# A change to a kernel

A Trainium2 kernel in raw Bass. Each change is traced through the code before it is run; then its result is given, and at the end why.

## The inputs

From the reference program:

~~~python
D_MODEL = 1024
BATCH = 1
SEQ = 512
DEPTH = 1
GRID_W = 64
CTX_LEN = 256
M_HEADS = 8
M_QK_DIM = 64
M_V_DIM = 128
M_QK = M_HEADS * M_QK_DIM
M_V = M_HEADS * M_V_DIM
M_CHUNK = 64
H_HEADS = 8
H_K_DIM = 128
H_V_DIM = 128
H_K = H_HEADS * H_K_DIM
H_V = H_HEADS * H_V_DIM
H_CHUNK = 16
FFN_HIDDEN = 2816
N_MOD = 9
EPS = 1e-6
PROJ_SIZES = (M_QK, M_QK, M_V, M_V, 2 * M_HEADS, 2 * M_HEADS,
              H_K, 2 * H_K, H_V, H_V, D_MODEL, D_MODEL)
ATTN_HEADS = 8
KV_HEADS = 2
HEAD_DIM = 64
Q_PER_KV = ATTN_HEADS // KV_HEADS
ATTN_WIDTH = ATTN_HEADS * HEAD_DIM
KV_WIDTH = KV_HEADS * HEAD_DIM
SSM_WIDTH = D_MODEL - ATTN_WIDTH
SSM_GROUP = 16
SSM_GROUPS = SSM_WIDTH // SSM_GROUP
SSM_STATE = 64
CMP_BLOCK = 32
CMP_STRIDE = 16
CMP_HIDDEN = 256
SEL_BLOCK = 64
SEL_TOPN = 16
WINDOW = 512
Q_BLOCK = 128
FORCE_SCORE = 1.0e4
ROPE_THETA = 10000.0
FFN_DIM = 2816
CONV_WIDTH = 3
NORM_EPS = 1e-6
IN_WIDTH = ATTN_WIDTH + 6 * KV_WIDTH + 3 * ATTN_HEADS + SSM_WIDTH
def setup_inputs(seed=0):
    out = dict(first_inputs(seed))
    for name, value in second_inputs(seed + 1).items():
        if name != "x":
            out[name + "_2"] = value
    return out
def setup_inputs(seed=0):
    import zlib
    import numpy as np
    out = dict(_drawn_inputs(seed))
    spreads = {}
    factors = {'lam_re_2': 200.0,
     'lam_im_2': 32.24,
     'log_step_2': 38.008,
     'b_re_2': 36.68,
     'b_im_2': 38.072,
     'c_re_2': 37.624,
     'c_im_2': 37.152}
    for name, (base, spread) in spreads.items():
        noise = np.random.default_rng([zlib.crc32(name.encode()), seed]).standard_normal(out[name].shape)
        drawn = base * np.exp(spread * noise) if base else spread * noise
        out[name] = jnp.asarray(drawn.astype(out[name].dtype))
    for name, factor in factors.items():
        out[name] = (out[name] * factor).astype(out[name].dtype)
    return out
~~~

## The kernel

This version passes the check below. Parts that the changes do not touch are left out, as marked.

~~~python
import math
from contextlib import ExitStack
import numpy as np
import concourse.bass as bass
from concourse import mybir
F32 = mybir.dt.float32
FR = mybir.dt.float32r
U8 = mybir.dt.uint8
ALU = mybir.AluOpType
ACT = mybir.ActivationFunctionType
AX = mybir.AxisListType
D = 1024
KT = 8
TL = 512
TC = 256
# ... lines 16 to 133 left out
    out["wmq"] = tiles(seg[0], 256)
    out["wmk"] = tiles(seg[1], 256)
    out["wmv"] = tiles(seg[2], 256)
# ... lines 137 to 142 left out
    out["wgate"] = tiles(wg, 128)
# ... lines 144 to 173 left out
    vec = {
        "cc": np.stack([f["c"][0].reshape(8, 128).T, f["c_ctx"].reshape(8, 128).T], 2).reshape(128, 16),
        "c2": cols(f["c_2"][0]),
        "ada_b": cols(f["ada_b"][0]), "ada2_b": cols(f["b_ada_2"][0]),
        "g_ffn1": cols(f["ffn1_norm"][0]), "g_mix": cols(f["mix_norm"][0]),
        "g_ffn2": cols(f["ffn2_norm"][0]), "g_fin": cols(f["final_norm"]),
# ... lines 180 to 203 left out
    def of(self, *event):
        self.n += self.by
        if self.value.setdefault(event, self.n) != self.n:
            raise ValueError(f"{event} happens twice")
        return self.sem, self.by
    def at(self, *event):
        return self, self.value.get(event, 0)
# ... lines 211 to 218 left out
    def wait_ge(self, signal, value):
        if self.counting:
            return
        if value <= 0:
            raise ValueError(f"no such event of {signal.value}")
        if self.met.get(id(signal), 0) < value:
            self.met[id(signal)] = value
            self.e.wait_ge(signal.sem, value)
class Ring:
    def __init__(self, bufs):
        self.bufs, self.of = list(bufs), {}
# ... lines 230 to 232 left out
    def take(self, w, *key):
        i, events = self.free.pop(0)
        for signal, *event in events:
            w.wait_ge(*signal.at(*event))
        self.of[key] = i
        return self.bufs[i]
    def give(self, key, *events):
        self.free.append((self.of[key], events))
    def __call__(self, *key):
        return self.bufs[self.of.get(key, 0)]
def mm(e, out, l, r, st, sp):
    return e.matmul(out, l, r, start=st, stop=sp)
# ... lines 245 to 259 left out
def build(nc, dr, out_dram, ctx):
    signals, rings = [], []
    def sig(name, by=1):
        signals.append(Signal(ctx.enter_context(nc.semaphore(name)), by))
        return signals[-1]
# ... lines 265 to 271 left out
    def al(name, n, dt=F32):
        c = nc.sbuf_tensor(f"{name}{count[0]}", [128, n], dt)
        count[0] += 1
        t = c.__enter__()
        held.append(c)
        return t[:, :]
# ... lines 278 to 284 left out
    def rows(ap, k):
        return ap.rearrange("p (k t) -> p k t", k=k)
# ... lines 287 to 289 left out
    X = al("x", KT * TL)
# ... lines 291 to 298 left out
    def vec(n):
        o, c = VOFF[n]
        return VECS[:, o:o + c]
# ... lines 302 to 316 left out
    lb, olb, mx, e0, e1 = [sm(16).rearrange("p (d h) -> p d h", d=2) for _ in range(5)]
# ... lines 318 to 320 left out
    def m1(i, c=0):
        return modv[:, 8 * i:8 * i + 8, c]
# ... lines 323 to 342 left out
    XM, XMC = al("xm", KT * TL), al("xmc", KT * TC)
    xm, xmc = rows(XM, KT), rows(XMC, KT)
# ... lines 345 to 349 left out
    XP = al("xp", KT * TL)
    xp = rows(XP, KT)
# ... lines 352 to 355 left out
    DD = [{n: al("dd", w) for n, w in (("qi", 512), ("kn", 768), ("S", 512), ("dc", 4))} for _ in range(2)]
    AT = [al("at", 512) for _ in range(2)]
# ... lines 358 to 366 stand in the diff
    VM = al("vm", 6 * 1032)
    vm = VM.rearrange("p (i h c) -> p i h c", i=6, h=8)
    GR4 = al("gr", 4 * 768)
    G, LFs, Bq, gr = [GR4[:, 768 * i:768 * i + 768] for i in range(4)]
# ... lines 371 to 383 stand in the diff
    BR2, BK = XC[:, 0:1024], XC[:, 1024:1536]
    DN = [sm(2) for _ in range(2)]
# ... lines 386 to 405 left out
    tab5 = nc.dram_tensor("s5_tables", (16, 128, 1280), F32, kind="Internal").ap()
    back_to(base)
    bn = [al("t", 512) for _ in range(3)]
    XM2 = al("xm", KT * TL)
# ... lines 410 to 443 left out
    CW = [al("cw", 1024).rearrange("p (m i c) -> p m i c", m=2, i=4) for _ in range(2)]
# ... lines 445 to 458 left out
    banks = ring([p[:, :] for p in PS])
# ... lines 460 to 476 left out
    def weight(key):
        i = slots.of.get((key,), 0)
        return slots.bufs[i][:, 0:key[2]], landed[i].at(key)
    def load(e, w, key, *done):
        ap = slots.take(w, key)
        e.dma_start(ap[:, 0:key[2]], dr[key[0]][key[1]][:, 0:key[2]]).then_inc(*landed[slots.of[(key,)]].of(key))
        slots.give((key,), *done)
    def sp_start(e, w):
        e.dma_start(VECS, dr["vec"]).then_inc(*ld.of("vec"))
        e.dma_start(CSTS, dr["cst"]).then_inc(*ld.of("cst"))
        e.dma_start(X, dr["x"]).then_inc(*xld.of("x"))
# ... lines 488 to 496 left out
    def pool_start(e, w):
        ap, there = weight(("m8", 0, 896))
        w.wait_ge(*there)
# ... lines 500 to 502 left out
    def act_square(e, w, name, src, T, k, sq, gain=1.0):
        e.activation(sq[k], src[:, k, :], ACT.Square, scale=gain).then_inc(*statA.of(name, k))
# ... lines 505 to 511 left out
    def pe_squares(e, w, name, T, n_k, sq, free=None):
# ... lines 513 to 516 left out
        mm(e, b[:, 0:T], ones128, sq[n_k - 1], False, True).then_inc(*statP.of(name))
        banks.give((name,), free or (statA, name, "ln"))
    def act_rsqrt(e, w, name, src, T, width, rs):
        e.activation(rs[:, 0:T], src[:, 0:T], ACT.Ln, scale=1.0 / width, bias=eps).then_inc(*statA.of(name, "ln"))
# ... lines 521 to 549 left out
    def pe_start(e, w):
# ... lines 551 to 554 left out
        for u in range(8):
            ap, there = weight(("ada", u, 2048))
            wv = rows(ap, KT)
# ... lines 558 to 648 left out
    def dve_mv(e, w, n):
# ... lines 650 to 652 left out
        ap, there = weight((name, u, 2048))
        wv = rows(ap, KT)
# ... lines 655 to 703 left out
    def split_hi(e, w, key, half_):
        ap, there = weight(key)
# ... lines 706 to 708 left out
    def split_lo(e, w, key, half_):
        ap, there = weight(key)
# ... lines 711 to 735 left out
    def act_norm3(e, w, parts, ybuf):
        for i, ((name, src, T, gain, shift, rs, hi, lo), k) in enumerate(norm_seq(parts)):
            w.wait_ge(*nuV.at(name, k))
            e.activation(hi[:, k, :], ybuf[i % 3][:, 0:T], ACT.Identity,
                         bias=shift[:, k:k + 1]).then_inc(*nhA.of(name, k))
# ... lines 741 to 753 left out
        for x, name, src, T, sq, gain, free in F.more["then"]:
            dve_square(e, w, name, T, m, sq)
    def pe_then(e, w, F):
        for x, name, src, T, sq, gain, free in F.more["then"]:
# ... lines 758 to 761 left out
        for key in keys[0:2]:
# ... lines 763 to 773 left out
    def act_ffn(e, w, F):
        hh_, hl_ = F.hid
        for i, (kind, n, q, j, key) in enumerate(F.tiles):
# ... lines 777 to 788 left out
            for x, (xh, xl, T) in enumerate(F.xs):
# ... lines 790 to 795 left out
                else:
                    cw, cb = F.more["conv"]
                    zb, ub = F.more["bufs"]
                    for y in range(2):
# ... lines 800 to 805 left out
                        e.activation(u, b, ACT.Identity, scale=cw[:, 2, f:f + 1],
                                     bias=cb[:, f:f + 1]).then_inc(*convA.of(j, y, "u"))
# ... lines 808 to 821 left out
    def dve_ffn(e, w, F):
# ... lines 823 to 830 left out
        for i, (kind, n, q, j, key) in enumerate(F.tiles):
# ... lines 832 to 858 left out
            else:
                for m in (2 * q, 2 * q + 1):
# ... lines 861 to 865 left out
                    for x, (xh, xl, T) in enumerate(F.xs):
                        dst, g = F.more["into"][x]
# ... lines 868 to 879 left out
        for kind, n, q, j, key in F.tiles:
# ... lines 881 to 898 left out
    def pe_ffn(e, w, F):
# ... lines 900 to 911 left out
        for x, (xh, xl, T) in enumerate(F.xs):
# ... lines 913 to 925 left out
        for i, (kind, n, q, j, key) in enumerate(F.tiles):
# ... lines 927 to 931 left out
            for y in range(2):
# ... lines 933 to 951 left out
                if kind == "in":
                    step(calls[i][y])
            if kind == "in" and F.more.get("tables"):
                pe_tables(e, w, j)
            if kind == "out":
# ... lines 957 to 959 left out
    F1 = Ffn("f1", "f1i", "f1o", GR1, [(*f1_x, TL), (*f1_c, TC)], f1_hid, gate="swiglu", half=f1_half, sil=sil1,
             into=[(xv, h1l), (xcv, h1c)], norm=("x", "c"), lead=1, mv=True,
             then=[(0, "mx", xv, TL, Q1X, None, None), (1, "mc", xcv, TC, Q1C, None, None)])
    f1_parts = [("x", xv, TL, a1l, m1(0), RSL, *f1_x), ("c", xcv, TC, a1c, m1(0, 1), RSC, *f1_c)]
# ... lines 964 to 977 left out
    def pe_ffn1(e, w):
        banks.take(w, "mod")
# ... lines 980 to 986 stand in the diff
        for k in range(n_k):
            e.scalar_tensor_tensor(out=dst[:, k, :], in0=src[:, k, :], scalar=gain[:, k:k + 1], in1=rs, op0=ALU.mult,
                                   op1=ALU.mult).then_inc(*done.of(name, k))
    def act_shift(e, w, name, n_k, shift, dst, scaled, done):
        for k in range(n_k):
            w.wait_ge(*scaled.at(name, k))
            e.activation(dst[:, k, :], dst[:, k, :], ACT.Identity, bias=shift[:, k:k + 1]).then_inc(*done.of(name, k))
    def columns(xrow, xcol, k):
        return xrow[:, k, :].rearrange("p (r c) -> p c r", c=64), xcol[:, k, :].rearrange("p (c r) -> p c r", r=8)
    def act_mix(e, w):
        w.wait_ge(*statP.at("mx"))
# ... lines 998 to 1018 stand in the diff
        out += [("prep", 0, n) for n in range(LEAD)]
        for h in range(8):
            for i in range(14):
# ... lines 1022 to 1044 stand in the diff
    vP, vV = sig("hg_v_pe"), sig("hg_v_dve")
    rG, rA, eV = sig("hg_log_pool"), sig("hg_exp_act"), sig("hg_fac_dve")
    pP, tV = sig("hg_prod_pe"), sig("hg_tile_dve")
# ... lines 1048 to 1050 left out
    FILL = [("whf", 0, "l", "b0", 0), ("whf", 0, "l", "b0", 1), ("whf", 0, "c", "b0", 2), ("whf", 1, "l", "b1", 0),
            ("whf", 1, "l", "b1", 1), ("whf", 1, "c", "b1", 2), ("whqg", 0, "l", "q", 0), ("whqg", 0, "l", "q", 1),
            ("whqg", 1, "l", "gs", 0), ("whqg", 1, "l", "gs", 1)]
    def sp_hgrn(e, w):
        def get(name, i):
            key = (name, i, 2048)
            ap = slots.take(w, key)
            e.dma_start(ap, dr[name][i]).then_inc(*landed[slots.of[(key,)]].of(key))
        w.wait_ge(*end1[0].at(*end1[1:]))
# ... lines 1060 to 1065 stand in the diff
            if item == "fill":
                h, p = a
                if p == 0 and h:
                    get("whf", h)
                    get("whqg", h)
# ... lines 1071 to 1074 left out
            elif item == "v":
                u, i = a
                if i == 0 and u:
# ... lines 1078 to 1089 stand in the diff
                hf = LEVELS[n]
                nb = 512 // (2 * hf)
                N = 7 * h + n
                rq, rk = factor_views(RB[N % 2][:, 0:512], hf), factor_views(RB[N % 2][:, 512:1024], hf)
                if N >= 2:
                    w.wait_ge(*eV.at(*divmod(N - 2, 7), "k", 1))
                for j in range(2):
# ... lines 1097 to 1099 left out
                    mid = b4[:, :, kh, ri:ri + 1].to_broadcast([128, nb, hf])
# ... lines 1101 to 1103 left out
            elif item == "state" and a[2] == 0:
# ... lines 1105 to 1113 left out
                e.tensor_tensor(sv4, bv[:, :, last:last + 1].to_broadcast([128, 4, 128]), bv,
                                ALU.subtract).then_inc(*sG.of(h, j, "l"))
                e.tensor_tensor(KS[:, 512:768], b[:, cl:cl + 1].to_broadcast([128, 256]), b[:, 512:768],
                                ALU.subtract).then_inc(*sG.of(h, j, "c"))
    def act_hgrn(e, w):
        for item, *a in HG:
            if item == "fill":
                h, p = a
                name, half_, which, dst, part = FILL[p]
# ... lines 1123 to 1125 left out
                bias = {"b0": vec("hb_f")[:, h:h + 1], "b1": vec("hb_f")[:, h + 8:h + 9], "q": vec("hb_q")[:, h:h + 1],
                        "gs": vec("hb_g")[:, h:h + 1]}[dst]
                o, T = (0, 512) if which == "l" else (512, 256)
                w.wait_ge(*fP.at(h, dst, which))
# ... lines 1130 to 1134 left out
                e.activation(z[dst][:, o:o + T], banks("fill", h, dst, which)[:, 0:T], ACT.Identity,
                             bias=bias).then_inc(*fA.of(h, dst, which))
# ... lines 1137 to 1151 left out
                for j in range(2):
                    e.activation(z[f"b{j}"], z[f"b{j}"], ACT.Ln, scale=olb[:, j, h:h + 1],
                                 bias=lb[:, j, h:h + 1]).then_inc(*fA.of(h, "ln", j))
# ... lines 1155 to 1160 left out
            elif item == "state":
# ... lines 1162 to 1171 left out
                elif s == 1:
                    w.wait_ge(*stP.at(h, j, "t1"))
                    e.activation(d["kn"][:, 0:512], banks("t1", h, j), ACT.Copy).then_inc(*stA.of(h, j, "k1"))
                    w.wait_ge(*stP.at(h, j, "t2"))
                    e.activation(d["kn"][:, 512:768], banks("t2", h, j)[:, 0:256], ACT.Copy).then_inc(*stA.of(h, j, "k2"))
            elif item == "out":
# ... lines 1178 to 1182 left out
                else:
                    w.wait_ge(*oP.at(h, "m"))
                    e.activation(SB[0], banks("m", h), ACT.Ln, scale=1.0 / 128, bias=eps).then_inc(*oA.of(h, "ln"))
                    w.wait_ge(*oA.at(h, "ln"))
                    e.activation(SB[0], SB[0], ACT.Exp, scale=-0.5).then_inc(*oA.of(h, "exp"))
    def dve_hgrn(e, w):
        for item, *a in HG:
# ... lines 1190 to 1216 left out
            elif item == "prep":
# ... lines 1218 to 1221 left out
                r, E = RB[N % 2], EB[N % 3]
# ... lines 1223 to 1225 left out
                if N >= 3:
                    w.wait_ge(*pP.at(*divmod(N - 3, 7)))
                e.tensor_tensor(E[:, 0:512], r[:, 0:512], z["q"], ALU.mult).then_inc(*eV.of(h, n, "q"))
# ... lines 1229 to 1234 stand in the diff
                w.wait_ge(*(tV.at("s", h, n - 1) if n else tV.at("d", h)))
                e.copy_predicated(rows(AT[h % 2], 4), m8v[:, n, :].unsqueeze(1).to_broadcast([128, 4, 128]),
                                  rows(banks("prod", h, n), 4)).then_inc(*tV.of("s", h, n))
            elif item == "diag":
# ... lines 1239 to 1242 left out
                e.tensor_tensor(rows(AT[h % 2], 4), rows(banks("diag", h), 4),
                                ident.unsqueeze(1).to_broadcast([128, 4, 128]), ALU.mult).then_inc(*tV.of("d", h))
# ... lines 1245 to 1272 left out
                e.tensor_tensor(hh[:, h, :].rearrange("p (r c) -> p r c", c=64),
                                SB[1].rearrange("p (c r) -> p r c", r=8),
                                HD[h % 2]["gs"].rearrange("p (c r) -> p r c", r=8), ALU.mult).then_inc(*oV.of(h, "t"))
# ... lines 1276 to 1284 stand in the diff
                name, half_, which, dst, part = FILL[p]
                ap, there = weight((name, h, 2048))
                wv = rows(ap, KT)
                src, T = (xp, 512) if which == "l" else (xmc, 256)
                w.wait_ge(*there)
                if part != 1:
# ... lines 1291 to 1296 stand in the diff
                    banks.give(("fill", h, dst, which), (fA, h, dst, which))
            elif item == "v":
                u, i = a
                ap, there = weight(("whv", u, 2048))
                wv = rows(ap, KT)
                l, c = (xp, 128 * i) if i < 4 else (xmc, 128 * (i - 4))
                w.wait_ge(*there)
                b = banks.take(w, "v", u, i)
                for k in range(KT):
# ... lines 1306 to 1311 stand in the diff
                b = banks.take(w, "prod", h, n)
                w.wait_ge(*eV.at(h, n, "k", 1))
                for c in range(4):
# ... lines 1315 to 1355 left out
            elif item == "out":
# ... lines 1357 to 1368 left out
                else:
                    b = banks.take(w, "m", h)
                    w.wait_ge(*oA.at(h, "sq"))
                    mm(e, b, ones128, SB[0], True, True).then_inc(*oP.of(h, "m"))
                    banks.give(("m", h), (oA, h, "ln"))
                    banks.give(("o", h), (oV, h, "u"))
# ... lines 1375 to 1396 stand in the diff
        w.wait_ge(*gtA.at("exp"))
        e.activation(LFs, LFs, ACT.Ln, bias=1.0).then_inc(*gtA.of("ln"))
        logs(e)
        for j in range(2):
            R = slice(32 * j, 32 * j + 32)
            w.wait_ge(*gtV.at("neg", j))
            e.activation(gr[R, 512:768], gr[R, 512:768], ACT.Exp, bias=nmc[R]).then_inc(*gtA.of("wc", j))
            w.wait_ge(*gtV.at("M", j))
            e.activation(wi[R, :], Mr[R, :], ACT.Exp, scale=-1.0, bias=mC[R]).then_inc(*gtA.of("wi", j))
            w.wait_ge(*gtV.at("gu", j))
            e.activation(gu[R, :], gu[R, :], ACT.Exp, scale=-1.0).then_inc(*gtA.of("gu", j))
        for i in range(4):
            w.wait_ge(*mlP.at("k", i))
# ... lines 1410 to 1420 stand in the diff
            e.tensor_scalar(G[:, o:o + T], banks("gate", o)[:, 0:T], vec("mb_gate"), None, ALU.add).then_inc(*gtV.of("G", o))
        w.wait_ge(*gtV.at("G", 512))
        e.scalar_tensor_tensor(out=LFs, in0=G, scalar=-1.0, in1=G, op0=ALU.mult, op1=ALU.min).then_inc(*gtV.of("abs"))
        w.wait_ge(*gtA.at("ln"))
        e.scalar_tensor_tensor(out=Bq[0:64, :], in0=G[64:128, :], scalar=0.0, in1=LFs[64:128, :], op0=ALU.min,
                               op1=ALU.subtract).then_inc(*gtV.of("lf"))
        w.wait_ge(*gtV.at("lf"))
        for j in range(2):
# ... lines 1429 to 1431 left out
            e.tensor_tensor_scan(Bq[R, 512:768][:, ::sgn], ones[R, 0:256], Bq[R, 512:768][:, ::sgn], 0.0, ALU.mult,
                                 ALU.add).then_inc(*gtV.of("bc", j))
            e.tensor_tensor_scan(Bq[R, 0:512][:, ::sgn], ones[R, 0:512], Bq[R, 0:512][:, ::sgn], 0.0, ALU.mult,
                                 ALU.add).then_inc(*gtV.of("bl", j))
            w.wait_ge(*gtV.at("bl", j))
            e.tensor_tensor(gr[R, :], G[R, :], Bq[R, :], ALU.subtract).then_inc(*gtV.of("g", j))
            w.wait_ge(*gtV.at("g", j))
            e.tensor_reduce(mxc[R], gr[R, 512:768], AX.X, ALU.max).then_inc(*gtV.of("max", j))
            w.wait_ge(*gtV.at("max", j))
            e.tensor_scalar(mxc[R], mxc[R], 0.0, None, ALU.max).then_inc(*gtV.of("max0", j))
            w.wait_ge(*gtV.at("max0", j))
            e.tensor_scalar(nmc[R], mxc[R], -1.0, None, ALU.mult).then_inc(*gtV.of("neg", j))
            e.tensor_tensor(mC[R], mxc[R], Bq[R, end:end + 1], ALU.add).then_inc(*gtV.of("mC", j))
            w.wait_ge(*gtV.at("mC", j))
            e.tensor_tensor_scan(Mr[R, ::sgn], gr[R, 0:512][:, ::sgn], gr[R, 0:512][:, ::sgn], mC[R], ALU.max,
                                 ALU.max).then_inc(*gtV.of("M", j))
            w.wait_ge(*gtV.at("M", j))
            e.tensor_tensor(gu[R, :], Bq[R, 0:512], Mr[R, :], ALU.add).then_inc(*gtV.of("gu", j))
            w.wait_ge(*gtA.at("wi", j))
            w.wait_ge(*gtV.at("gu", j))
            e.tensor_scalar(Mr[R, :], Mr[R, :], -1.0, None, ALU.mult).then_inc(*gtV.of("nM", j))
        w.wait_ge(*brL.at("k"))
        for u in range(4):
            for i in (4, 5, 0, 1, 2, 3):
                w.wait_ge(*mlP.at("v", u, i))
                e.tensor_tensor(vm[:, i, 2 * u:2 * u + 2, 0:128],
# ... lines 1458 to 1467 stand in the diff
                e.tensor_tensor(kn[:, i, 256 * u:256 * u + 256], banks("kn", u, i)[:, 0:256], BK[:, 256 * u:256 * u + 256],
                                ALU.add).then_inc(*mlV.of("kn", u, i))
        w.wait_ge(*mlP.at("tc1"))
        e.tensor_copy(gC, banks("tc1")[:, 0:256]).then_inc(*mlV.of("gC"))
        e.tensor_copy(wcC, banks("tc1")[:, 256:384]).then_inc(*mlV.of("wcC"))
        w.wait_ge(*mlP.at("tc2"))
        e.tensor_copy(wC, banks("tc2")[:, 0:256]).then_inc(*mlV.of("wC"))
        e.tensor_copy(uC, banks("tc2")[:, 256:512]).then_inc(*mlV.of("uC"))
        w.wait_ge(*mlV.at("uC"))
        for j in range(2):
            for i in range(2):
                e.tensor_tensor(kw[:, j, i, :].rearrange("p (h d) -> p h d", h=8),
                                kn[:, i, :].rearrange("p (h d) -> p h d", h=8),
                                wcv[:, i, 32 * j:32 * j + 8].unsqueeze(2).to_broadcast([128, 8, 64]),
                                ALU.mult).then_inc(*mlV.of("kw", j, i))
        for j in range(2):
            for pr in range(4):
                b = banks("C", j, pr)
                w.wait_ge(*mlP.at("C", j, pr))
# ... lines 1487 to 1504 stand in the diff
            w.wait_ge(*there)
            for i in (4, 5, 0, 1, 2, 3):
                l, c = (xm, 128 * i) if i < 4 else (xmc, 128 * (i - 4))
                b = banks.take(w, "v", u, i, "m")
                for k in range(KT):
# ... lines 1510 to 1526 stand in the diff
            w.wait_ge(*there)
            for j in range(2):
                i = 2 * u + j
                b = banks.take(w, "k", i)
                for k in range(KT):
                    m = mm(e, b, wv[:, k, 128 * j:128 * j + 128], xm[:, k, :], k == 0, k == KT - 1)
                m.then_inc(*mlP.of("k", i))
                banks.give(("k", i), (mlA, "k", i))
            for i in range(2):
                b = banks.take(w, "kn", u, i)
                for k in range(KT):
                    m = mm(e, b[:, 0:256], xmc[:, k, 128 * i:128 * i + 128], wv[:, k, :], k == 0, k == KT - 1)
                m.then_inc(*mlP.of("kn", u, i))
                banks.give(("kn", u, i), (mlV, "kn", u, i))
        b = banks.take(w, "tc1")
        w.wait_ge(*gtA.at("gu", 1))
        w.wait_ge(*gtV.at("nM", 1))
        for i in range(6):
            m = e.transpose(b[:, 64 * i:64 * i + 64], gr[0:64, 128 * i:128 * i + 128], ident[0:64, 0:64])
        m.then_inc(*mlP.of("tc1"))
        banks.give(("tc1",), (mlV, "wcC"))
# ... lines 1548 to 1552 left out
        m.then_inc(*mlP.of("tc2"))
        banks.give(("tc2",), (mlV, "uC"))
        w.wait_ge(*mlV.at("kw", 1, 1))
        for j in range(2):
            for pr in range(4):
                b = banks.take(w, "C", j, pr)
                for i in range(2):
                    m = mm(e, b[:, 0:258], kw[:, j, i, 128 * pr:128 * pr + 128],
                           vm[:, 4 + i, 2 * pr:2 * pr + 2, :].rearrange("p h c -> p (h c)"), i == 0, i == 1)
                m.then_inc(*mlP.of("C", j, pr))
# ... lines 1563 to 1595 left out
    def act_scan(e, w):
        w.wait_ge(*mlV.at("C", 1, 3, 1))
        for item, n in ML:
            h, j = UNIT[n]
            col = 32 * j + h
            if item == "decay":
# ... lines 1602 to 1606 left out
                for i, (o, lo, hi) in enumerate(spans(n)):
                    p = o + 128 * i - lo
                    e.activation(a[:, p:p + 128], NM[:, 128 * i:128 * i + 128], ACT.Exp,
                                 bias=gCv[:, i, col:col + 1]).then_inc(*dcA.of(n, i, 0))
                    if hi - lo > 128:
                        r = (128 * i + 128, 512) if j == 0 else (0, 128 * i)
                        e.activation(a[:, o + r[0] - lo:o + r[1] - lo], NB[:, r[0]:r[1]], ACT.Exp,
                                     bias=gCv[:, i, col:col + 1]).then_inc(*dcA.of(n, i, 1))
# ... lines 1615 to 1625 left out
    def dve_scan(e, w):
        for item, n in ML:
# ... lines 1628 to 1646 left out
            elif item == "div":
                for hf in range(2):
# ... lines 1649 to 1663 left out
                    for t in range(2):
                        dst = hn[:, 2 * hf + t, 128 * h:128 * h + 128]
                        if j == 0:
                            e.tensor_scalar(dst, nt[:, 129 * t:129 * t + 128], dn[:, t:t + 1], None,
                                            ALU.mult).then_inc(*dvV.of(n, hf, "h", t))
                        else:
                            e.scalar_tensor_tensor(out=dst, in0=nt[:, 129 * t:129 * t + 128], scalar=dn[:, t:t + 1], in1=dst,
                                                   op0=ALU.mult, op1=ALU.add).then_inc(*dvV.of(n, hf, "h", t))
# ... lines 1672 to 1677 stand in the diff
                for i in range(4):
                    b = banks.take(w, "sc", h, i)
                    mm(e, b, kt[PR, h // 2, 128 * i:128 * i + 128], qt[PR, h // 2, :], True, True).then_inc(*sqP.of(h, i))
# ... lines 1681 to 1684 left out
            if item == "decay":
                b = banks.take(w, "dc", n)
                mm(e, b, ident[0:64, col:col + 1].to_broadcast([64, 128]), Mr[0:64, :], True, True).then_inc(*dcP.of(n))
# ... lines 1688 to 1691 left out
            elif item == "out":
                a, sp = AB[n % 3], spans(n)
                w.wait_ge(*wtV.at(n, 3))
                for hf in range(2):
                    b = banks.take(w, "i", n, hf)
                    for t in range(2):
                        T = 2 * hf + t
                        ss = list(range(0, T + 1) if j == 0 else range(T, 4))
                        for i in ss:
                            o, lo, hi = sp[i]
                            c = o - lo + 128 * T
                            m = mm(e, b[:, 129 * t:129 * t + 129], a[:, c:c + 128], vm[:, i, h, :], i == ss[0], i == ss[-1])
                    m.then_inc(*ouP.of(n, hf, "i"))
                    b = banks.take(w, "e", n, hf)
                    for t in range(2):
                        T = 2 * hf + t
                        m = mm(e, b[:, 129 * t:129 * t + 129], qt[PR, pr, 128 * T:128 * T + 128], csl[PR, j, pr, :], True, True)
# ... lines 1709 to 1717 left out
    WP = [("wpp", m, 2048) for m in range(8)]
# ... lines 1719 to 1724 left out
        for key in WO:
# ... lines 1726 to 1729 left out
        for key in WM:
# ... lines 1731 to 1734 left out
    def act_merge(e, w):
        w.wait_ge(*endF[0].at(*endF[1:]))
        split_hi(e, w, WO[0], mg_half)
        for k in range(KT):
            e.activation(mg_x[0][:, k, :], xm[:, k, :], ACT.Copy).then_inc(*txA.of("x", k))
        for T in range(4):
# ... lines 1741 to 1744 left out
        e.activation(ssq, ssq, ACT.Ln, scale=1.0 / 128, bias=eps).then_inc(*rnA.of("ln"))
        w.wait_ge(*rnA.at("ln"))
        e.activation(ssq, ssq, ACT.Exp, scale=-0.5).then_inc(*rnA.of("exp"))
        for u, key in enumerate(WO):
            split_hi(e, w, mg_next(key), mg_half)
            mg_half.give((key,), (mgP, "o", 2 * u + 1))
            for h in (2 * u, 2 * u + 1):
# ... lines 1752 to 1754 left out
                e.activation(SGB[h % 4], banks("wo", h), ACT.Sigmoid, bias=vec("mb_o")[:, h:h + 1]).then_inc(*mgA.of("o", h))
        for m, key in enumerate(WG_):
            split_hi(e, w, mg_next(key), mg_half)
            mg_half.give((key,), (mgP, "g", m, 1))
            for j in range(2):
# ... lines 1760 to 1764 left out
                e.activation(SGB[(2 * m + j) % 4], banks("wgg", m, j), ACT.Sigmoid,
                             bias=vec(("mb_gm", "mb_gh")[j])[:, m:m + 1]).then_inc(*mgA.of("g", m, j))
        w.wait_ge(*mgP.at("g", 7, 1))
        for k in range(KT):
            w.wait_ge(*mgG.at(k))
            e.activation(mg_x[0][:, k, :], sv[:, k, :], ACT.Copy).then_inc(*txA.of("s", k))
        logs(e)
        for u, key in enumerate(WM):
# ... lines 1773 to 1785 left out
    def dve_merge(e, w):
        w.wait_ge(*endF[0].at(*endF[1:]))
        split_lo(e, w, WO[0], mg_half)
        for k in range(KT):
            w.wait_ge(*txA.at("x", k))
            e.tensor_tensor(mg_x[1][:, k, :], xm[:, k, :], mg_x[0][:, k, :].bitcast(F32), ALU.subtract).then_inc(*txV.of("x", k))
        for T in range(4):
            w.wait_ge(*rnA.at("sq", T))
            e.tensor_reduce(ssq[:, 8 * T:8 * T + 8],
                            XMC[:, 1024 * (T % 2):1024 * (T % 2) + 1024].rearrange("p (h c) -> p h c", h=8), AX.X,
                            ALU.add).then_inc(*rnV.of("sum", T))
        w.wait_ge(*rnA.at("exp"))
        for T in range(4):
            v = hn[:, T, :].rearrange("p (h c) -> p h c", h=8)
            e.tensor_tensor(v, v, ssq[:, 8 * T:8 * T + 8].unsqueeze(2).to_broadcast([128, 8, 128]),
                            ALU.mult).then_inc(*rnV.of("hn", T))
        for u, key in enumerate(WO):
# ... lines 1803 to 1808 left out
        for m, key in enumerate(WG_):
# ... lines 1810 to 1818 left out
        for u, key in enumerate(WM):
# ... lines 1820 to 1825 left out
                dve_square(e, w, "n2", TL, k, SQM)
            for m in (2 * u, 2 * u + 1):
# ... lines 1828 to 1833 stand in the diff
        for m in range(8):
            w.wait_ge(*mgV.at("s", m, 1))
            e.tensor_tensor(sv[:, m, :], SGB[(2 * m) % 4], SGB[(2 * m + 1) % 4], ALU.add).then_inc(*mgG.of(m))
    def pe_merge(e, w):
# ... lines 1838 to 1840 left out
        for u, key in enumerate(WO):
# ... lines 1842 to 1857 left out
        for m_, key in enumerate(WG_):
# ... lines 1859 to 1866 left out
            ap, there = weight(WP[m_])
            wv = rows(ap, KT)
            w.wait_ge(*there)
# ... lines 1870 to 1876 left out
        for u, key in enumerate(WM):
# ... lines 1878 to 1901 left out
    def act_tables(e, w, j):
# ... lines 1903 to 1907 left out
        if j < 16:
# ... lines 1909 to 1913 left out
            e.activation(s, IOT, ACT.Copy, scale=c16["ph"][:, j:j + 1]).then_inc(*tbA.of(j, "sn"))
            e.activation(c, IOT, ACT.Identity, scale=c16["ph"][:, j:j + 1], bias=quarter).then_inc(*tbA.of(j, "cs"))
        n = j - 1
        if 0 <= n < 16:
# ... lines 1918 to 1920 left out
            e.activation(q1, b[:, 0:128], ACT.Copy).then_inc(*tbA.of(n, "q1"))
            e.activation(q2, b[:, 128:256], ACT.Copy).then_inc(*tbA.of(n, "q2"))
# ... lines 1923 to 1929 left out
    def dve_tables(e, w, j):
# ... lines 1931 to 1939 left out
        if j < 16:
            jt, ii = j // 4, j % 4
            wv = SB5[jt % 2]
# ... lines 1943 to 1947 left out
            e.tensor_scalar(b1, wv[:, 0, ii, :], c16["fr"][:, c], None, ALU.mult).then_inc(*tbV.of(j, "b1"))
            e.tensor_scalar(b2, wv[:, 1, ii, :], c16["fr"][:, c], None, ALU.mult).then_inc(*tbV.of(j, "b2"))
# ... lines 1950 to 2033 left out
    def act_proj(e, w):
# ... lines 2035 to 2048 left out
        for y in range(2):
            if y:
                w.wait_ge(*cpP.at("h", 0, 1))
            for j in range(1, 16, 2):
                e.activation(rj[:, j, :, :], xk[:, y, :, 2 * j:2 * j + 481:16], ACT.Identity,
                             bias=pe[:, y, j:j + 1]).then_inc(*cpA.of("r", y, j))
# ... lines 2055 to 2115 left out
    def pe_b2(e, w):
        def project(key, y, name, free, ready=False):
            ap, there = weight(key)
            wv = rows(ap, KT)
# ... lines 2120 to 2142 left out
        ap, there = weight(("w2v", 0, 2048))
        apg, thereg = weight(("w2g", 0, 192))
        wv, wgv = rows(ap, KT), rows(apg, KT)
# ... lines 2146 to 2157 left out
        for y in range(2):
            ws = [weight(("c1" + "kv"[y], i, 2048)) for i in range(2)]
            wv = [rows(ap, 8) for ap, there in ws]
# ... lines 2161 to 2252 left out
    def act_att(e, w):
# ... lines 2254 to 2256 left out
        for item, n, *more in B2:
# ... lines 2258 to 2269 left out
            elif item == "exps":
# ... lines 2271 to 2275 left out
                for y in range(2):
                    if n >= 2:
                        w.wait_ge(*tnP.at(n - 2, y))
                    e.activation(PB[(2 * n + y) % 4][:, 0:W], scores(n, y), ACT.Exp, scale=-1.0,
                                 bias=C2M[n % 4][:, y:y + 1],
# ... lines 2281 to 2445 left out
    def pe_att(e, w):
# ... lines 2447 to 2450 left out
        for item, n, *more in B2:
# ... lines 2452 to 2533 left out
            elif item == "sum":
                jt, ii = n // 4, n % 4
                wv = CW[jt % 2]
# ... lines 2537 to 2552 left out
    def act_glu(e, w):
# ... lines 2554 to 2556 left out
        for m in range(4):
            w.wait_ge(*glP.at(m))
            e.activation(y2[:, m, :], banks("glu", m), ACT.Sigmoid, bias=vec("b_glu")[:, m:m + 1]).then_inc(*glA.of("sig", m))
# ... lines 2560 to 2590 left out
    def pe_glu(e, w):
        w.wait_ge(*glA.at("gelu", 3))
        for m_ in range(4):
            ap, there = weight(("wglu", m_ // 2, 1024))
            wv = rows(ap, 4)
            w.wait_ge(*there)
# ... lines 2597 to 2604 left out
        for m_ in range(8):
            ap, there = weight(("w2o", m_ // 2, 2048))
            wv = rows(ap, KT)
            w.wait_ge(*there)
# ... lines 2609 to 2683 left out
        dve_att(e, w)
        dve_glu(e, w)
        dve_ffn3(e, w)
# ... lines 2687 to 2692 stand in the diff
        pool_proj(e, w)
        pool_att(e, w)
        pool_ffn(e, w, F3)
# ... lines 2696 to 2733 left out
~~~

## The check

Each version is built for the chip and then run in the instruction-level simulator with its race detector on. The run must end, and the outputs must be finite and agree with the reference within bounds. A version can fail by a data race, a semaphore race, a deadlock, NaN or inf, wrong values, a read of memory that it has not written, or a refusal by the build. The simulator fills memory that was never written with NaN and refuses most reads of bytes that still belong to an earlier tile. The race detector takes semaphore waits and drains, with what follows from them, as order. Queue order serves between TensorE's matmuls and transposes, except in the row-tile case below; on another engine it does not order a compute instruction's write after an earlier compute instruction's read, whatever the distance. It also counts as data races, when nothing orders them, two engines on one PSUM bank and 32-partition quadrant, reads included; two matmuls from different row tiles of one tiling mode into one bank and quadrant; and two Pool instructions in which different Q7 cores both read or both write the same 16 partitions, the cores being counted from each operand's start partition. A wait on an engine's compute instruction covers its earlier compute instructions. Most reads of SBUF or PSUM bytes last written under another tensor's name are refused, padding included.

## Change 1, to the kernel above

~~~diff
--- before.py
+++ after.py
@@ -358,9 +358,12 @@
     E3 = al("e", 1024)
     BR = XC[:, 0:1024]
     KS = XC[:, 1024:1792]
-    RB = [XM[:, 1024 * i:1024 * i + 1024] for i in range(2)]
-    EB = [XM[:, 2048:3072], XM[:, 3072:4096], E3]
+    RB = [X[:, 1024 * i:1024 * i + 1024] for i in range(2)]
+    EB = [X[:, 2048:3072], X[:, 3072:4096], E3]
+    xsave = nc.dram_tensor("latents", (128, 4096), F32, kind="Internal").ap()
+    HGRN_TOP = 8 * TL + 2 * 1536 + 2 * 512 + 2 * (2 * 512 + 4 * 768) + 2 * 1796 + 2 * 512 + 1024 - 4096 + 4096
     back_to(after_hh)
+    MLSTM_SIZE = 4096 + 6192 + 4 * 768 + 512 + 1024 + 4 * TL + 1024 + 3 * 256 + 128 + 1032 + 1280
     HN = al("hn", 4096)
     hn = rows(HN, 4)
     after_hn = len(held)
@@ -371,13 +374,15 @@
     Mr = al("mr", 512)
     WG = al("wg", 1024)
     wi, gu = WG[:, 0:512], WG[:, 512:1024]
-    qt, kt = rows(al("qt", 4 * TL), 4), rows(al("kt", 4 * TL), 4)
+    kt = rows(al("kt", 4 * TL), 4)
     kn = rows(al("kn", 1024), 2)
     gC, wC, uC, wcC = al("gc", 256), al("wc", 256), al("uc", 256), al("wcc", 128)
     gCv, wCv, uCv = [z.rearrange("p (i r) -> p i r", i=4) for z in (gC, wC, uC)]
     wcv = wcC.rearrange("p (i r) -> p i r", i=2)
     csl = al("cs", 2 * 4 * 129).rearrange("p (d j c) -> p d j c", d=2, j=4)
     A3 = al("a", 1280)
+    al("below", HGRN_TOP - MLSTM_SIZE)
+    qt = rows(al("qt", 4 * TL), 4)
     kw = HN[:, 0:2048].rearrange("p (d i c) -> p d i c", d=2, i=2)
     cols4 = sm(6)
     mxc, nmc, mC = cols4[0:64, 0:1], cols4[0:64, 1:2], cols4[0:64, 2:3]
@@ -980,7 +985,8 @@
         pe_ffn(e, w, F1)
         banks.give(("mod",), (setup, "mod2"))
     nmV, nmA = sig("mixnorm_dve"), sig("mixnorm_act")
-    pmV, pmA = sig("perm_dve"), sig("perm_act")
+    pmA, pmG = sig("perm_act"), sig("mixnorm_pool")
+    saveL, backL = sig("x_saved", 16), sig("x_back", 16)
     brL = sig("brow", 16)
     def dve_norm(e, w, name, src, n_k, gain, rs, dst, done):
         w.wait_ge(*statA.at(name, "exp"))
@@ -998,21 +1004,21 @@
         act_rsqrt(e, w, "mx", banks("mx"), TL, D, mn[2])
         w.wait_ge(*statP.at("mc"))
         act_rsqrt(e, w, "mc", banks("mc"), TC, D, mn[3])
-        act_shift(e, w, "mx", KT, m1(3), xm, nmV, nmA)
+        for k in range(KT):
+            src, dst = columns(xm, xp, k)
+            w.wait_ge(*nmV.at("mx", k))
+            e.activation(dst, src, ACT.Identity, bias=m1(3)[:, k:k + 1]).then_inc(*pmA.of(k))
         act_shift(e, w, "mc", KT, m1(3, 1), xmc, nmV, nmA)
-        for k in range(1, KT, 2):
-            src, dst = columns(xm, xp, k)
-            w.wait_ge(*nmA.at("mx", k))
-            e.activation(dst, src, ACT.Copy).then_inc(*pmA.of("h", k))
+    def pool_mix(e, w):
+        for k in range(KT):
+            w.wait_ge(*pmA.at(k))
+            e.tensor_tensor(xm[:, k, :], xm[:, k, :], m1(3)[:, k:k + 1].to_broadcast([128, TL]),
+                            ALU.add).then_inc(*pmG.of(k))
     def dve_mix(e, w):
         w.wait_ge(*end1[0].at(*end1[1:]))
         w.wait_ge(*setup.at("h2l"))
         dve_norm(e, w, "mx", xv, KT, aml, mn[2], xm, nmV)
         dve_norm(e, w, "mc", xcv, KT, amc, mn[3][:, 0:TC], xmc, nmV)
-        for k in range(0, KT, 2):
-            src, dst = columns(xm, xp, k)
-            w.wait_ge(*nmA.at("mx", k))
-            e.tensor_copy(dst, src).then_inc(*pmV.of("h", k))
     LEAD = 2
     def hgrn_items():
         out = [("fill", 0, p) for p in range(10)] + [("v", 0, i) for i in range(6)]
@@ -1022,23 +1028,28 @@
                 n = i // 2
                 out += [("state", h, j, s) for j, s in {1: [(0, 0)], 3: [(0, 1)], 4: [(1, 0)], 5: [(0, 2)], 6: [(1, 1)],
                                                         8: [(1, 2)]}.get(i, [])]
-                if i < 10 and h < 7:
-                    out.append(("fill", h + 1, i))
+                fill = [("fill", h + 1, i)] if i < 10 and h < 7 else []
+                out += fill if i < 9 else []
                 if i in (10, 11, 12) and h < 6:
                     out.append(("v", h // 2 + 1, 3 * (h % 2) + i - 10))
+                out += [("early", n) for n in {(6, 10): [0], (6, 12): [1], (7, 0): [2], (7, 2): [3], (7, 5): [4],
+                                               (7, 8): [5]}.get((h, i), [])]
+                out += [("drain", n) for n in {(7, 3): [0], (7, 6): [1], (7, 9): [2], (7, 12): [3]}.get((h, i), [])]
                 if i < 2 and h:
                     out.append(("out", h - 1, i))
                 if i == 1:
                     out.append(("diag", h))
                 if i % 2:
                     out.append(("prod", h, n))
+                    if i == 13:
+                        out.append(("sel", h, 6))
                     if n + LEAD < 7:
                         out.append(("prep", h, n + LEAD))
                     elif h < 7:
                         out.append(("prep", h + 1, n + LEAD - 7))
                 elif n:
                     out.append(("sel", h, n - 1))
-            out.append(("sel", h, 6))
+                out += fill if i == 9 else []
         return out + [("out", 7, 0), ("out", 7, 1)]
     HG = hgrn_items()
     fP, fA, fV = sig("hg_fill_pe"), sig("hg_fill_act"), sig("hg_fill_dve")
@@ -1060,6 +1071,8 @@
         get("whf", 0)
         get("whqg", 0)
         get("whv", 0)
+        w.wait_ge(*nmV.at("mx", KT - 1))
+        e.dma_start(xsave, X).then_inc(*saveL.of("x"))
         w.wait_ge(*nmV.at("mc", KT - 1))
         e.dma_start(BR, dr["brow"][:, 1024:2048]).then_inc(*brL.of("h"))
         for item, *a in HG:
@@ -1078,12 +1091,17 @@
                     get("whv", u)
                 if i == 5:
                     slots.give((("whv", u, 2048),), (vP, u, 5))
+            elif item == "early":
+                n, = a
+                if n == 0:
+                    load(e, w, ("wgate", 0, 1024), (mlP, "gate", 512))
+                elif n in (2, 4):
+                    load(e, w, ("wmq", n // 2 - 1, 2048), (mlP, "q", n - 1))
     def factor_views(buf, hf):
         return buf.rearrange("p (n u x) -> p n u x", n=512 // (2 * hf), u=2)
     def pool_hgrn(e, w):
-        w.wait_ge(*pmA.at("h", KT - 1))
-        w.wait_ge(*pmV.at("h", KT - 2))
         w.wait_ge(*nmV.at("mc", KT - 1))
+        w.wait_ge(*saveL.at("x"))
         for item, *a in HG:
             if item == "prep":
                 h, n = a
@@ -1229,6 +1247,11 @@
                 for j in range(2):
                     e.tensor_tensor(Ek[:, :, j, :], rk[:, :, j, :], factor_views(z[f"k{j}"][:, 0:512], hf)[:, :, j, :],
                                     ALU.mult).then_inc(*eV.of(h, n, "k", j))
+            elif item == "drain":
+                i, = a
+                w.wait_ge(*mlP.at("q", i))
+                e.tensor_scalar(qt[:, i, :], banks("q", i), vec("mb_q")[:, i:i + 1], 0.125, ALU.add,
+                                ALU.mult).then_inc(*mlV.of("q", i))
             elif item == "sel":
                 h, n = a
                 w.wait_ge(*pP.at(h, n))
@@ -1276,9 +1299,6 @@
     def pe_hgrn(e, w):
         def square(o, l, r, c, st=True, sp=True):
             return mm(e, o[:, 128 * c:128 * c + 128], l, r, st, sp)
-        w.wait_ge(*pmA.at("h", KT - 1))
-        w.wait_ge(*pmV.at("h", KT - 2))
-        w.wait_ge(*nmA.at("mc", KT - 1))
         for item, *a in HG:
             if item == "fill":
                 h, p = a
@@ -1291,6 +1311,7 @@
                     banks.take(w, "fill", h, dst, which)
                 b = banks("fill", h, dst, which)
                 for k in {0: range(0, 4), 1: range(4, 8), 2: range(8)}[part]:
+                    w.wait_ge(*(pmA.at(k) if which == "l" else nmA.at("mc", k)))
                     m = mm(e, b[:, 0:T], wv[:, k, 128 * half_:128 * half_ + 128], src[:, k, :], k == 0, k == KT - 1)
                 if part:
                     m.then_inc(*fP.of(h, dst, which))
@@ -1306,6 +1327,20 @@
                     m = mm(e, b[:, 0:256], l[:, k, c:c + 128], wv[:, k, :], k == 0, k == KT - 1)
                 m.then_inc(*vP.of(u, i))
                 banks.give(("v", u, i), (vV, u, i))
+            elif item == "early":
+                n, = a
+                key = ("wgate", 0, 1024) if n < 2 else ("wmq", n // 2 - 1, 2048)
+                ap, there = weight(key)
+                wv = rows(ap, KT)
+                w.wait_ge(*there)
+                w.wait_ge(*pmG.at(KT - 1))
+                name = ("gate", 512 * n) if n < 2 else ("q", n - 2)
+                src, T, c = (xmc, 256, 0) if n == 1 else (xm, 512, 0 if n < 2 else 128 * (n % 2))
+                b = banks.take(w, *name)
+                for k in range(KT):
+                    m = mm(e, b[:, 0:T], wv[:, k, c:c + 128], src[:, k, :], k == 0, k == KT - 1)
+                m.then_inc(*mlP.of(*name))
+                banks.give(name, (gtV, "G", 512 * n) if n < 2 else (mlV, "q", n - 2))
             elif item == "prod":
                 h, n = a
                 E = EB[(7 * h + n) % 3]
@@ -1375,22 +1410,18 @@
     mlP, mlV, mlA = sig("ml_pe"), sig("ml_dve"), sig("ml_act")
     gtV, gtA = sig("ml_gate_dve"), sig("ml_gate_act")
     def sp_mlstm(e, w):
+        for u in range(2):
+            load(e, w, ("wmv", u, 2048), (mlP, "v", u, 3))
         w.wait_ge(*endH[0].at(*endH[1:]))
         e.dma_start(BR2, dr["brow"][:, 0:1024]).then_inc(*brL.of("m"))
         e.dma_start(BK, dr["bkrow"]).then_inc(*brL.of("k"))
-        load(e, w, ("wgate", 0, 1024), (mlP, "gate", 512))
-        for u in range(4):
+        for u in range(2, 4):
             load(e, w, ("wmv", u, 2048), (mlP, "v", u, 3))
         for u in range(2):
-            load(e, w, ("wmq", u, 2048), (mlP, "q", 2 * u + 1))
-        for u in range(2):
             load(e, w, ("wmk", u, 2048), (mlP, "kn", u, 1))
+        e.dma_start(X, xsave).then_inc(*backL.of("x"))
     def act_mlstm(e, w):
         w.wait_ge(*endH[0].at(*endH[1:]))
-        for k in range(1, KT, 2):
-            src, dst = xp[:, k, :].rearrange("p (c r) -> p r c", r=8), xm[:, k, :].rearrange("p (r c) -> p r c", c=64)
-            e.activation(dst, src, ACT.Copy).then_inc(*pmA.of("m", k))
-        w.wait_ge(*pmV.at("m", KT - 2))
         w.wait_ge(*gtV.at("abs"))
         e.activation(LFs, LFs, ACT.Exp).then_inc(*gtA.of("exp"))
         e.preload_act_table_set("natural_log")
@@ -1410,11 +1441,6 @@
             e.activation(kt[:, i, :], banks("k", i), ACT.Identity, bias=vec("mb_k")[:, i:i + 1]).then_inc(*mlA.of("k", i))
     def dve_mlstm(e, w):
         w.wait_ge(*endH[0].at(*endH[1:]))
-        for k in range(0, KT, 2):
-            src, dst = xp[:, k, :].rearrange("p (c r) -> p r c", r=8), xm[:, k, :].rearrange("p (r c) -> p r c", c=64)
-            e.tensor_copy(dst, src).then_inc(*pmV.of("m", k))
-        w.wait_ge(*pmA.at("m", KT - 1))
-        w.wait_ge(*pmV.at("m", KT - 2))
         e.memset(vm[:, :, :, 128:129], 1.0).then_inc(*mlV.of("one"))
         for o, T in ((0, 512), (512, 256)):
             w.wait_ge(*mlP.at("gate", o))
@@ -1458,10 +1484,6 @@
                                 banks("v", u, i, "m")[:, 0:256].rearrange("p (h c) -> p h c", h=2),
                                 BR2[:, 256 * u:256 * u + 256].rearrange("p (h c) -> p h c", h=2),
                                 ALU.add).then_inc(*mlV.of("v", u, i))
-        for i in range(4):
-            w.wait_ge(*mlP.at("q", i))
-            e.tensor_scalar(qt[:, i, :], banks("q", i), vec("mb_q")[:, i:i + 1], 0.125, ALU.add,
-                            ALU.mult).then_inc(*mlV.of("q", i))
         for u in range(2):
             for i in range(2):
                 w.wait_ge(*mlP.at("kn", u, i))
@@ -1487,18 +1509,6 @@
                 e.tensor_copy(csl[0:64, j, pr, :], b[0:64, 0:129]).then_inc(*mlV.of("C", j, pr, 0))
                 e.tensor_copy(csl[64:128, j, pr, :], b[64:128, 129:258]).then_inc(*mlV.of("C", j, pr, 1))
     def pe_mlstm(e, w):
-        w.wait_ge(*pmA.at("m", KT - 1))
-        w.wait_ge(*pmV.at("m", KT - 2))
-        ap, there = weight(("wgate", 0, 1024))
-        wv = rows(ap, KT)
-        w.wait_ge(*there)
-        for r, o in ((xm, 0), (xmc, 512)):
-            b = banks.take(w, "gate", o)
-            T = r.shape[2]
-            for k in range(KT):
-                m = mm(e, b[:, 0:T], wv[:, k, :], r[:, k, :], k == 0, k == KT - 1)
-            m.then_inc(*mlP.of("gate", o))
-            banks.give(("gate", o), (gtV, "G", o))
         for u in range(4):
             ap, there = weight(("wmv", u, 2048))
             wv = rows(ap, KT)
@@ -1510,17 +1520,6 @@
                     m = mm(e, b[:, 0:256], l[:, k, c:c + 128], wv[:, k, :], k == 0, k == KT - 1)
                 m.then_inc(*mlP.of("v", u, i))
                 banks.give(("v", u, i, "m"), (mlV, "v", u, i))
-        for u in range(2):
-            ap, there = weight(("wmq", u, 2048))
-            wv = rows(ap, KT)
-            w.wait_ge(*there)
-            for j in range(2):
-                i = 2 * u + j
-                b = banks.take(w, "q", i)
-                for k in range(KT):
-                    m = mm(e, b, wv[:, k, 128 * j:128 * j + 128], xm[:, k, :], k == 0, k == KT - 1)
-                m.then_inc(*mlP.of("q", i))
-                banks.give(("q", i), (mlV, "q", i))
         for u in range(2):
             ap, there = weight(("wmk", u, 2048))
             wv = rows(ap, KT)
@@ -1672,6 +1671,7 @@
     def pe_scan(e, w):
         w.wait_ge(*mlV.at("C", 1, 3, 1))
         w.wait_ge(*mlA.at("k", 3))
+        w.wait_ge(*mlV.at("q", 3))
         for item, n in ML:
             if item == "scores":
                 h, PR = n, slice(64 * (n % 2), 64 * (n % 2) + 64)
@@ -1828,6 +1828,7 @@
                 if m == 7:
                     dve_square(e, w, "n2", TL, 6, SQM)
                 w.wait_ge(*mgP.at("y", m))
+                w.wait_ge(*backL.at("x"))
                 e.scalar_tensor_tensor(out=xv[:, m, :], in0=banks("wmo", m), scalar=m1(5)[:, m:m + 1], in1=xv[:, m, :],
                                        op0=ALU.mult, op1=ALU.add).then_inc(*mgV.of("x", m))
     def pool_merge(e, w):
@@ -2687,6 +2688,7 @@
     def gpsimd_program(e, w):
         pool_start(e, w)
         pool_ffn(e, w, F1)
+        pool_mix(e, w)
         pool_hgrn(e, w)
         pool_merge(e, w)
         pool_ffn(e, w, F2)
~~~

### Trace

1. Hunks in order.
   - Buffers: `RB`/`EB` move from `XM` to `X`; DRAM `xsave`; `qt` moves above a `below` pad.
   - Signals: `pmV` goes; `pmG`, `saveL`, `backL` come.
   - Mix: ACT shifts and permutes `xm` into `xp`; new `pool_mix` shifts `xm` in place; the DVE permute goes.
   - `hgrn_items`: new "early" and "drain" items; `sel` 6 and fill 9 change place.
   - `sp_hgrn`: saves `X`, loads `wgate` and `wmq` early. `pool_hgrn`: permute waits become `saveL`.
   - `dve_hgrn`: drains banks `q` into `qt`. `pe_hgrn`: per-k waits; gate and q matmuls in "early".
   - `sp/act/dve/pe_mlstm`: permute back, gate and q matmuls and q drain go; `X` is reloaded.
   - `pe_scan` waits for `mlV q 3`; `dve_merge` waits for `backL`; `pool_mix` enters the Pool program.

2. Does the in-place shift race? DVE writes `xm[:, k, :]` and raises `nmV mx k`; ACT waits for that, reads it into `xp` and raises `pmA k`; Pool does `w.wait_ge(*pmA.at(k))` and only then writes. Trip 0, trip 4 and trip 7 are alike. PE's first read of the shifted `xm` is in "early", behind `pmG.at(KT - 1)`. Both Pool inputs are in SBUF and start at partition 0, so each core keeps its own 16 partitions. Closed by those two waits.

3. Do the `xp` and `xmc` reads still have waits? Each fill matmul has `w.wait_ge(*(pmA.at(k) if which == "l" else nmA.at("mc", k)))`. For head 0, fills 0, 1 and 2 cover all eight k of both, and the `v` items come after all ten fills on the same engine. Closed.

4. `X` as scratch. SP waits for `nmV mx 7`, by which time DVE has finished reading `xv`, and saves `X`. Pool writes `RB` only after `saveL.at("x")`. DVE's `E` at N = 0 is `X[:, 2048:3072]`, whose product reads `r`, filled by Pool after that wait; the wait in DVE between them stands in left-out lines 1223 to 1225. The reload stands after `endH` on SP, and `dve_merge` waits for `backL` before touching `xv`. All views carry the tensor `X`, so the name does not change. No fault in the printed lines.

5. `qt` placement, in floats per partition.
   - `HGRN_TOP` = 4096 + 3072 + 1024 + 8192 + 3592 + 1024 + 1024 = 22024.
   - `MLSTM_SIZE` = 4096 + 6192 + 3072 + 512 + 1024 + 2048 + 1024 + 768 + 128 + 1032 + 1280 = 21176.
   - `below` is 848, positive, so `qt` starts at 22024, just above `E3` if nothing is padded.
   - The four-float `dc` tiles would shift `E3` if the allocator rounded sizes up; the printed lines do not settle it. The allocations in 352 to 355 are left out as well. The growth is about 3.3 KiB and the total cannot be formed.

6. Item order. `sel(h, 6)` now follows `prod(h, 6)` at i = 13. Its factors were prepared at i = 9, so `pP(h, 6)` can be reached. Fill 9 moves behind the `prep` of its own step; it is a fill of head h + 1, which that `prep`, of head h, does not read. Neither blocks.

7. The PSUM banks in "early". PE does `b = banks.take(w, *name)`, eight matmuls, then `banks.give(name, (gtV, "G", 512 * n) if n < 2 else (mlV, "q", n - 2))`. Question: who raises `gtV G 0`, and when must PE wait for it?
   - The raiser is `dve_mlstm`: `e.tensor_scalar(G[:, o:o + T], banks("gate", o)[:, 0:T], ...).then_inc(*gtV.of("G", o))`. It stands after `w.wait_ge(*endH[0].at(*endH[1:]))`, the end of the HGRN part. The "drain" items raise only `mlV q`. So `G 0` cannot come while HGRN items remain.
   - The ring is strictly first in, first out: `take` does `i, events = self.free.pop(0)` and waits for every event in it; `give` appends at once, when PE's program is written, with an event that may lie in the future. A bank whose event is far off is not skipped.

8. Counting. Each bank is used over 512 fp32 columns, which is 2 KiB; the Trainium skill gives PSUM eight such banks per partition. After the give of `gate 0` at (6, 10) its bank is last in the free list with at most seven entries ahead, fewer if any bank is still held. Later takes whose lines or items are printed:
   - (6, 11): `prod(6, 5)`, first.
   - (6, 12): `gate 512`, second.
   - (6, 13): `prod(6, 6)`, third.
   - (7, 0): `q 0`, fourth.
   - (7, 1): `m` of `out(6, 1)` and `prod(7, 0)`, fifth and sixth.
   - (7, 2): `q 1`, seventh.
   - (7, 3): `prod(7, 1)`, eighth.

   The left-out takes for `diag`, `o` and the states can only bring the bank round sooner. By `prod(7, 1)` at the latest, PE pops the `gate 0` bank and emits a wait for `gtV G 0`.

9. Does a cycle close? PE stands at that wait. DVE's `sel(7, 1)` has `w.wait_ge(*pP.at(h, n))`, and `pP(7, 1)` comes from the stopped PE or from PE work behind the stop. DVE therefore never leaves `dve_hgrn`, never reaches `dve_mlstm`, and never writes `G`. PE waits for DVE and DVE for PE.
   - Could the event already have been met? `gtV.of("G", 0)` is the first increment of `gtV` in printed DVE code, and nothing in `dve_hgrn` as printed raises it.
   - In the version before, the gate matmuls stood in `pe_mlstm`, where DVE could reach `G` independently. The bank came round harmlessly then.

10. The q banks: `q 0` is taken at (7, 0) and drained by DVE at (7, 3), whose item needs only `mlP q 0`, so those events lie inside HGRN. They add no certain cycle. The `mlV q 3` wait in `pe_scan` covers the drain of `qt`.

11. SP: `sp_mlstm` loads two `wmv` before `endH`, into slots whose release events depend on left-out slot counts; not decided here.

12. Weighing. The padding question in step 5 is only possible. The bank cycle of steps 7 to 9 holds on every schedule, because the ring order is fixed in the program. The forecast is that the engines stop around the start of head 7, with PE waiting for the gate bias add.

Verdict before the run: it deadlocks (chance of passing: 4 in 100).

### Result

The version deadlocked.

~~~text
DeadlockException: Deadlock detected!
simulate(): machine quiescent with 28 timeline(s) still parked — deadlock:
  core 0 I-14347: parked on SemWait { wait: SyncWait { sync_type: semaphore, id: 161, ant_name: Some("ml_gate_dve"), wait_mode: sem_ge_imm, wait_value: Some(1), wait_reg: None }, receive_overhead_ns: 12 }
  core 0 I-1595: parked on SemWait { wait: SyncWait { sync_type: semaphore, id: 154, ant_name: Some("hg_state_pe"), wait_mode: sem_ge_imm, wait_value: Some(43), wait_reg: None }, receive_overhead_ns: 8 }
  core 0 I-306: parked on SemWait { wait: SyncWait { sync_type: semaphore, id: 157, ant_name: Some("hg_out_dve"), wait_mode: sem_ge_imm, wait_value: Some(16), wait_reg: None }, receive_overhead_ns: 0 }
  core 0 I-5710: parked on SemWait { wait: SyncWait { sync_type: semaphore, id: 149, ant_name: Some("hg_prod_pe"), wait_mode: sem_ge_imm, wait_value: Some(58), wait_reg: None }, receive_overhead_ns: 11 }
[cut]
~~~

## Trying a fix

Steps 7 to 9 found it: `ml_gate_dve` at 1 is `gtV G 0`, and the wait for `hg_out_dve` at 16 is likely `endH`. The repair must take the gate banks after the last HGRN item.

~~~diff
--- before.py
+++ after.py
@@ -1033,5 +1033,5 @@
                 if i in (10, 11, 12) and h < 6:
                     out.append(("v", h // 2 + 1, 3 * (h % 2) + i - 10))
-                out += [("early", n) for n in {(6, 10): [0], (6, 12): [1], (7, 0): [2], (7, 2): [3], (7, 5): [4],
+                out += [("early", n) for n in {(7, 0): [2], (7, 2): [3], (7, 5): [4],
                                                (7, 8): [5]}.get((h, i), [])]
                 out += [("drain", n) for n in {(7, 3): [0], (7, 6): [1], (7, 9): [2], (7, 12): [3]}.get((h, i), [])]
@@ -1051,5 +1051,5 @@
                     out.append(("sel", h, n - 1))
                 out += fill if i == 9 else []
-        return out + [("out", 7, 0), ("out", 7, 1)]
+        return out + [("out", 7, 0), ("out", 7, 1), ("early", 0), ("early", 1)]
     HG = hgrn_items()
     fP, fA, fV = sig("hg_fill_pe"), sig("hg_fill_act"), sig("hg_fill_dve")
~~~

No HGRN item now takes a bank behind a gate bank, and DVE can pass `endH` to raise `G`. SP loads `wmq` before `wgate`, matching PE. The q banks stay tight: with eight banks and likely two transposes per state, `q 0` returns at `prod(7, 1)`, after what its drain needs, and `q 1` at the second transpose of (7, 6). Rounding of the `dc` tiles under `qt` and the SBUF total remain open, so success is likely, not certain. Chance of passing: 77 in 100.

The patched version read memory that it had not written, or went out of bounds.

~~~text
RuntimeError: Attempt to read data for sbuf tensor e76 (id: 83) accessed memory that's potentially conflicting with
  - qt91 (line 275, 
~~~

### A second try, on top of the first

The first fault is gone: the engines run into the drains, where a layout fault that it hid shows. A read of `e76`, which is `E3`, meets bytes of `qt91`. From `E3` at 76, fifteen allocations lead to `qt` at 91, with `below` before it. `HGRN_TOP` is 22024 floats and `MLSTM_SIZE` 21176, so `below` has 848 and `qt` starts exactly at the unrounded end of `E3`. Each of the two `dc` tiles holds only 16 bytes. If sizes are rounded to 32 bytes, they lift `E3` by 8 floats, while every mLSTM size is already a multiple of 32 bytes; this is the likely overlap. The drain at (7, 3) writes `qt` while `E3` still serves products. The repair tried here puts `qt` above the rounded end. Enlarging `below` does this without moving any lower buffer.

~~~diff
--- before.py
+++ after.py
@@ -382,5 +382,5 @@
     csl = al("cs", 2 * 4 * 129).rearrange("p (d j c) -> p d j c", d=2, j=4)
     A3 = al("a", 1280)
-    al("below", HGRN_TOP - MLSTM_SIZE)
+    al("below", HGRN_TOP - MLSTM_SIZE + 32)
     qt = rows(al("qt", 4 * TL), 4)
     kw = HN[:, 0:2048].rearrange("p (d i c) -> p d i c", d=2, i=2)
~~~

`below` becomes 880 floats, and 32 spare floats exceed the 8 that rounding to 32 bytes adds; they also cover 64 bytes, where `dc` adds 24 and `cs` gives 8 back. The cost is 128 bytes per partition, a small risk to a total that cannot be formed. The larger risk is a bigger allocation in the left-out lines 352 to 355, though the terms of `HGRN_TOP` look complete. A later fault in the `X` reload may still hide. Chance of passing: 73 in 100.

The patched version passed the check.

The last run confirms both repairs together, though the patched version was not run on a chip. The patch cures both faults. It gives up the early place of the gate matmuls, which the change had put into head 6: they now follow the last HGRN item. The "must" of the first try is too strict: the gate banks could also be taken a little earlier, as long as the `gate 0` bank does not come round before PE has issued all that `endH` needs. Rounding of the `dc` tiles rests on allocator lines not printed, and the first try's count of when the q banks return rests on left-out PE lines; neither is proven. Another place to mend is `HGRN_TOP` itself, with each `dc` counted at its rounded size.

## Why change 1 failed

The rule of the first fault comes from the code: `take` pops strictly in order and waits for the event, so a bank may go back with a future event only if that event can come before the ring wraps. Before the change the gate matmuls stood in `pe_mlstm`, where DVE could already reach `G`.

The second fault has its own rule: a tile that is placed above a live buffer and must stay clear of it has to start at or above the end that the allocator really gives that buffer. The sum of the requested sizes is only a lower bound. Before the change `qt` lay in the mLSTM layout and was first written after `endH`, so bytes shared with HGRN buffers did no harm. By the requested sizes it did not reach `E3` there.

A chip would hang on the first fault too, since the Trainium skill's debugging page names unsatisfiable semaphore waits as a cause of hangs.

The trace in hindsight. The forecast was right, and by the true cause. Steps 7 to 9 decided it: the event of `gate 0` lies behind `endH`, and the ring never skips a bank. Recounted, 22024, 21176 and 848 hold as sums of requested sizes, and so does the list of eight takes as an upper bound.

Step 8 left the takes of `diag` and `o` out of its count as unprinted. With them the stop falls at `prod(7, 0)`, earlier than its bound `prod(7, 1)`, and the 58 in the message fits that if the diagonal counts on `pP`.

The padding doubt of step 5 was a real second fault that the deadlock hid: with 848 floats the run failed on an overlap of `E3` and `qt`, and with 880 it passed. The size of the overlap is not shown. The two `wmv` loads of step 11 still stand before `endH` in the patched version, now behind the `wgate` load, and do not block there.

To carry over. When a producer is moved earlier in a program that hands out banks from a first-in-first-out ring, check that the event freeing its bank can still come before the ring wraps, counting every take on that engine up to the point where the releasing engine may reach that event. When a tile is placed against the end of a live buffer by a sum of sizes, leave room for the allocator's rounding.
